# A change to a kernel

A Trainium2 kernel in Tile for eight cores. Each change is traced through the code before it is run; then its result is given, and at the end why.

## The inputs

From the reference program:

~~~python
D_MODEL = 1024
BATCH = 1
SEQ = 256
DEPTH = 2
ATT_HEADS = 8
ATT_KV_HEADS = 2
HEAD_DIM = 64
WINDOW = 128
ATT_BLOCK = 128
ATT_WIDTH = ATT_HEADS * HEAD_DIM
KV_WIDTH = ATT_KV_HEADS * HEAD_DIM
CONV_WIDTH = 512
CONV_K = 3
POOL_SIZES = (2, 4, 8, 16)
POOL_GROUP = 128
POOL_WIDTH = 512
SGU_GROUPS = 4
SGU_CHUNK = 128
SGU_WIDTH = 512
SGU_GROUP = SGU_WIDTH // SGU_GROUPS
N_BRANCH = 4
BRANCH_WIDTH = 512
IN_COLS = ATT_WIDTH + 2 * KV_WIDTH + 3 * CONV_WIDTH + POOL_WIDTH + 2 * SGU_WIDTH + N_BRANCH * D_MODEL
FFN_HIDDEN = 2816
N_EXPERTS = 8
TOP_K = 2
N_DENSE = (DEPTH + 1) // 2
N_MOE = DEPTH // 2
RMS_EPS = 1e-6
NEG_INF = -1e30
kernel_name = "hybrid_gated_multimixer_moe_trunk"
_drawn_inputs = setup_float32
def setup_float32(seed: int = 0) -> dict:
    key = jax.random.key(0)
    ks = jax.random.split(key, 24)
    nrm = lambda k, shape, scale: jax.random.normal(k, shape, jnp.float32) * scale
    gain = lambda k, shape: 1.0 + 0.05 * jax.random.normal(k, shape, jnp.float32)
    return {
        "x": nrm(ks[0], (BATCH, SEQ, D_MODEL), 1.0),
        "ln_mix_g": gain(ks[1], (DEPTH, D_MODEL)),
        "w_in": nrm(ks[2], (DEPTH, D_MODEL, IN_COLS), D_MODEL ** -0.5),
        "attn_sinks": nrm(ks[3], (DEPTH, ATT_HEADS), 1.0),
        "conv_w": nrm(ks[4], (DEPTH, CONV_K, CONV_WIDTH), CONV_K ** -0.5),
        "pool_w": nrm(ks[5], (DEPTH, len(POOL_SIZES), POOL_GROUP, POOL_GROUP), POOL_GROUP ** -0.5),
        "pool_scale": gain(ks[6], (DEPTH, POOL_WIDTH)),
        "sgu_w": nrm(ks[7], (DEPTH, SGU_GROUPS, SGU_CHUNK, SGU_CHUNK), SGU_CHUNK ** -0.5),
        "sgu_b": gain(ks[8], (DEPTH, SGU_GROUPS, SGU_CHUNK)),
        "w_branch": nrm(ks[9], (DEPTH, N_BRANCH, BRANCH_WIDTH, D_MODEL), BRANCH_WIDTH ** -0.5),
        "w_out": nrm(ks[10], (DEPTH, D_MODEL, D_MODEL), D_MODEL ** -0.5),
        "ln_ffn_g": gain(ks[11], (DEPTH, D_MODEL)),
        "dense_w_gate": nrm(ks[12], (N_DENSE, D_MODEL, FFN_HIDDEN), D_MODEL ** -0.5),
        "dense_w_up": nrm(ks[13], (N_DENSE, D_MODEL, FFN_HIDDEN), D_MODEL ** -0.5),
        "dense_w_down": nrm(ks[14], (N_DENSE, FFN_HIDDEN, D_MODEL), FFN_HIDDEN ** -0.5),
        "router_w": nrm(ks[15], (N_MOE, D_MODEL, N_EXPERTS), D_MODEL ** -0.5),
        "router_b": nrm(ks[16], (N_MOE, N_EXPERTS), 0.01),
        "moe_w_gate": nrm(ks[17], (N_MOE, N_EXPERTS, D_MODEL, FFN_HIDDEN), D_MODEL ** -0.5),
        "moe_w_up": nrm(ks[18], (N_MOE, N_EXPERTS, D_MODEL, FFN_HIDDEN), D_MODEL ** -0.5),
        "moe_w_down": nrm(ks[19], (N_MOE, N_EXPERTS, FFN_HIDDEN, D_MODEL), FFN_HIDDEN ** -0.5),
        "ln_final_g": gain(ks[20], (D_MODEL,)),
    }
def setup_float32(seed=0):
    import zlib
    import numpy as np
    out = dict(_drawn_inputs(seed))
    spreads = {}
    factors = {'attn_sinks': 2.871, 'router_b': 6.418}
    for name, (base, spread) in spreads.items():
        noise = np.random.default_rng([zlib.crc32(name.encode()), seed]).standard_normal(out[name].shape)
        drawn = base * np.exp(spread * noise) if base else spread * noise
        out[name] = __import__('jax').numpy.asarray(drawn.astype(out[name].dtype))
    for name, factor in factors.items():
        out[name] = (out[name] * factor).astype(out[name].dtype)
    return out
def setup_inputs():
    return {k: jnp.asarray(v).astype(jnp.bfloat16) for k, v in setup_float32(0).items()}
~~~

## The kernel

This version passes the check below.

~~~python
import ml_dtypes
import numpy as np
import concourse.bass as bass
from concourse import mybir
F32 = mybir.dt.float32
BF = mybir.dt.bfloat16
ALU = mybir.AluOpType
ACTF = mybir.ActivationFunctionType
AX = mybir.AxisListType
D = 1024
S = 256
IN_COLS = 7936
COL_Q, COL_K, COL_V, COL_C, COL_P, COL_U, COL_SV, COL_G = 0, 512, 640, 768, 2304, 2816, 3328, 3840
FH = 352
EH = 2816
NHT = 22
CAP = 96
EPS = 1e-6
ALL = ("core_a", "core_b", "hbm")
PAIR = ("core_a", "core_b")
def input_shard_spec():
    return {
        "attn_sinks": (None, ALL),
        "conv_w": (None, None, ALL),
        "pool_w": (None, PAIR, None, "hbm"),
        "pool_scale": (None, ALL),
        "sgu_w": (None, PAIR, None, None),
        "sgu_b": (None, PAIR, None),
        "w_branch": (None, "hbm", None, PAIR),
        "w_out": (None, None, ALL),
        "ln_ffn_g": (None, ALL),
        "dense_w_gate": (None, None, ALL),
        "dense_w_up": (None, None, ALL),
        "dense_w_down": (None, ALL, None),
        "moe_w_gate": (None, ALL, None, None),
        "moe_w_up": (None, ALL, None, None),
        "moe_w_down": (None, ALL, None, None),
    }
def _tables():
    p = np.arange(128)[:, None]
    f = np.arange(128)[None, :]
    ident = (p == f).astype(np.float32)
    neg = -1e30
    m_prev = np.where(f > p, 0.0, neg)
    m_cur = np.where(f <= p, 0.0, neg)
    amask = np.concatenate([m_cur, m_prev, m_cur], axis=1)
    upper = (p <= f).astype(np.float32)
    strict = (p < f).astype(np.float32)
    tab = np.concatenate([ident, amask, upper, strict], axis=1)
    bands = []
    t = np.arange(256)[None, :]
    s = np.arange(256)[:, None]
    for w in (2, 4, 8, 16):
        cnt = np.minimum(t + 1, w)
        m = ((s <= t) & (s > t - w)) / cnt - (s == t)
        bands.append(np.concatenate([m[:128, :128], m[:128, 128:], m[128:, 128:]], axis=1))
    bands = np.concatenate(bands, axis=1)
    f32 = np.broadcast_to(np.arange(256)[None, :], (128, 256))
    sel = np.concatenate([np.broadcast_to(np.eye(8)[e][None, :], (128, 8)) for e in range(8)], axis=1)
    return (tab.astype(ml_dtypes.bfloat16), bands.astype(ml_dtypes.bfloat16),
            np.ascontiguousarray(f32, dtype=np.float32), np.ascontiguousarray(sel, dtype=np.float32))
def kernel(tc, ins, outs):
    nc = tc.nc
    out = outs[0]
    pe, dve, act, pool_e, sp = nc.tensor, nc.vector, nc.scalar, nc.gpsimd, nc.sync
    pid = sp.partition_id()
    tab_np, bands_np, f32_np, sel_np = _tables()
    tab_d = nc.inline_tensor(tab_np, name="tab_c")
    bands_d = nc.inline_tensor(bands_np, name="bands_c")
    f32_d = nc.inline_tensor(f32_np, name="f32_c")
    sel_d = nc.inline_tensor(sel_np, name="sel_c")
    import contextlib
    es = contextlib.ExitStack()
    ET = mybir.EngineType
    with es:
        cst = es.enter_context(tc.sbuf_pool(name="cst", bufs=1))
        exch = es.enter_context(tc.sbuf_pool(name="exch", bufs=1))
        wts = es.enter_context(tc.sbuf_pool(name="wts", bufs=1))
        wk = es.enter_context(tc.sbuf_pool(name="wk", bufs=1))
        wk2 = es.enter_context(tc.sbuf_pool(name="wk2", bufs=2))
        ps = es.enter_context(tc.psum_pool(name="ps", bufs=1))
        cnt = [0]
        def T(pool, shape, dt=BF, name=None, tag=None, **kw):
            cnt[0] += 1
            nm = f"{name}_{cnt[0]}"
            return pool.tile(shape, dt, name=nm, tag=tag or nm, **kw)
        def mm(dt=F32, shape=None):
            return T(ps, shape or [128, 512], dt, name="mm", tag="mm", bufs=4)
        def sm(dt=F32, shape=None):
            return T(ps, shape or [128, 512], dt, name="sm", tag="sm", bufs=2)
        r_br = T(exch, [128, 8, 256], name="r_br")
        r_mg = T(exch, [128, 2, 8, 256], name="r_mg")
        r_x = T(exch, [128, 8, 256], name="r_x")
        r_st = T(exch, [128, 8, 2], F32, name="r_st")
        r_a2a = T(exch, [128, 8, 256], name="r_a2a")
        r_y = r_mg[:].rearrange("p i r f -> p (i r f)")[:, 0:1024].rearrange("p (r f) -> p r f", r=8)
        r_f = r_br[:]
        AG = dict(repeat="R p f -> S p R f")
        A2A = dict(rearrange="R p S f -> S p R f")
        NSEM = 18
        cc = es.enter_context(tc.collective(replica_groups=[list(range(8))],
                                            shared_outs=[r_br[:], r_mg[:], r_x[:], r_st[:], r_a2a[:]], sems=NSEM))
        nsem = [0]
        es.enter_context(tc.manual_schedule(engines={ET.PE, ET.DVE, ET.Activation, ET.Pool, ET.SP}))
        def send(dst, src, kind):
            sem = cc.sems[nsem[0]]
            nsem[0] += 1
            n = cc.remote_dma_broadcast_einops(dst, src, remote_sem=sem, **kind)
            return sem, n, dst
        def land(tok):
            cc.wait_inc(tok[0], tok[1], acquire=[tok[2]])
        SYNC = mybir.DependencyInfo(mybir.DependencyClass.Sync, mybir.DependencyReason.DATA)
        def load(out_, in_, gate=None):
            i = sp.dma_start(out=out_, in_=in_)
            if gate is not None:
                tc.add_manual_dep(i.ins, gate.ins.name, SYNC, reason="load order")
        def mul(out_, a, b):
            return dve.tensor_tensor(out=out_, in0=a, in1=b, op=ALU.mult)
        XT = 45056 + 19 * 4096
        xin = T(wts, [128, 2, D], name="xin", offset=XT + 4096)
        for b in range(2):
            load(xin[:, b], ins["x"][0, b * 128:b * 128 + 128])
        tab = T(cst, [128, 768], name="tab")
        ident, amask, upper, strict = tab[:, 0:128], tab[:, 128:512], tab[:, 512:640], tab[:, 640:768]
        act.dma_start(out=tab[:], in_=tab_d[:, :])
        gmix = T(cst, [128, 8], name="gmix")
        act.dma_start(out=gmix[:], in_=ins["ln_mix_g"][0].rearrange("(k p) -> p k", p=128),
                      allow_slow_non_contiguous=True)
        ones = T(cst, [128, 128], name="ones")
        dve.memset(ones[:], 1.0)
        onesf = T(cst, [128, 128], F32, name="onesf")
        dve.memset(onesf[:], 1.0)
        identf = T(cst, [128, 128], F32, name="identf")
        W_FFN = 24 * 1024 + 512
        WGU = 22 * 2048
        class MixW:
            pass
        def proj_tiles(w):
            w.w1 = T(wts, [128, 8, 384], name="w1", offset=0)
            w.w2 = T(wts, [128, 8, 256], name="w2", offset=6144)
        def rest_tiles(w):
            w.w3 = T(wts, [128, 8, 2, 256], name="w3", offset=10240)
            w.wb = T(wts, [128, 8, 256], name="wb", offset=18432)
            w.wo = T(wts, [128, 8, 128], name="wo", offset=22528)
        queue = []
        def feed(n, gate=None):
            for _ in range(n):
                queue.pop(0)(gate)
        def load_proj(w, l):
            src = ins["w_in"][l].rearrange("(k p) c -> p k c", p=128)
            def cols(dst, off, n):
                queue.append(lambda gate: load(dst, src[:, :, bass.ds(off, n)], gate))
            cols(w.w1[:, :, 0:64], pid * 64 + COL_Q, 64)
            cols(w.w1[:, :, 128:192], (pid // 4) * 64 + COL_K, 64)
            cols(w.w1[:, :, 64:128], pid * 64 + COL_C, 64)
            cols(w.w1[:, :, 192:256], pid * 64 + (COL_C + 512), 64)
            cols(w.w2[:, :, 0:64], (pid // 4) * 64 + COL_V, 64)
            cols(w.w2[:, :, 64:192], (pid // 2) * 128 + COL_P, 128)
            cols(w.w2[:, :, 192:256], pid * 64 + COL_SV, 64)
            cols(w.w1[:, :, 320:384], pid * 64 + (COL_C + 1024), 64)
            cols(w.w1[:, :, 256:320], pid * 64 + COL_U, 64)
        def load_gates(w, l, j, gate=None):
            src = ins["w_in"][l].rearrange("(k p) c -> p k c", p=128)
            load(w.w3[:, :, j, :],
                 src[:, :, bass.ds((pid % 2) * 2048 + (pid // 2) * 256 + (COL_G + j * 1024), 256)], gate)
        def load_branch(w, l, j, gate=None):
            load(w.wb[64 * j:64 * j + 64], ins["w_branch"][l, j].rearrange("(r p) c -> p r c", p=64), gate)
        def load_out(w, l, gate=None):
            load(w.wo[:], ins["w_out"][l].rearrange("(k p) c -> p k c", p=128), gate)
        mw0 = MixW()
        proj_tiles(mw0)
        rest_tiles(mw0)
        load_proj(mw0, 0)
        feed(9)
        load_gates(mw0, 0, 0)
        load_gates(mw0, 0, 1)
        load_branch(mw0, 0, 0)
        load_branch(mw0, 0, 1)
        load_out(mw0, 0)
        ppid = pool_e.partition_id()
        snk = T(cst, [128, 2], name="snk")
        pool_e.dma_start(out=snk[:], in_=ins["attn_sinks"].rearrange("l h -> h l").broadcast_to([128, 2]),
                         allow_slow_non_contiguous=True)
        convw = T(cst, [128, 2, 3], name="convw")
        pool_e.dma_start(out=convw[64:128], in_=ins["conv_w"].rearrange("l j c -> c l j"),
                         allow_slow_non_contiguous=True)
        sgw = T(cst, [128, 2, 128], name="sgw")
        pool_e.dma_start(out=sgw[:], in_=ins["sgu_w"].rearrange("l g t s -> t (l g) s"))
        sgb = T(cst, [1, 2, 128], name="sgb")
        pool_e.dma_start(out=sgb[:], in_=ins["sgu_b"].rearrange("l g t -> g l t"))
        bands = T(cst, [128, 384], name="bands")
        pool_e.dma_start(out=bands[:], in_=bands_d[:, bass.ds((ppid // 2) * 384, 384)])
        plw = T(cst, [128, 2, 64], name="plw")
        pool_e.dma_start(out=plw[:], in_=ins["pool_w"].rearrange("l g c d -> c (l g) d"))
        pls = T(cst, [64, 2], name="pls")
        pool_e.dma_start(out=pls[:], in_=ins["pool_scale"].rearrange("l c -> c l"), allow_slow_non_contiguous=True)
        xown = T(cst, [128, 2, 128], name="xown")
        gow = T(cst, [128, 4], name="gow")
        sel = T(cst, [128, 8], F32, name="sel")
        rw = T(cst, [128, 8, 8], name="rw")
        rb = T(cst, [128, 8], name="rb")
        gfin = T(cst, [128, 128], name="gfin")
        iota = T(cst, [128, 256], F32, name="iota")
        def late_params(gate):
            load(xown[:], ins["x"][0].rearrange("(b p) d -> p b d", p=128)[:, :, bass.ds(pid * 128, 128)], gate)
            sp.dma_start(out=gow[:, 0:2], in_=ins["ln_ffn_g"].rearrange("l p -> p l"), allow_slow_non_contiguous=True)
            sp.dma_start(out=gow[:, 2:3], in_=ins["ln_mix_g"][1:2].rearrange("l p -> p l")[bass.ds(pid * 128, 128)],
                         allow_slow_non_contiguous=True)
        def router_params(gate):
            load(sel[:], sel_d[:, bass.ds(pid * 8, 8)], gate)
            load(rw[:], ins["router_w"][0].rearrange("(k p) e -> p k e", p=128), gate)
            load(rb[:], ins["router_b"].broadcast_to([128, 8]), gate)
            load(gfin[:], ins["ln_final_g"][None, :][:, bass.ds(pid * 128, 128)].broadcast_to([128, 128]), gate)
            load(iota[:], f32_d[:, :], gate)
        late_params(None)
        negid = T(cst, [128, 128], name="negid")
        iotm = T(cst, [128, 256], F32, name="iotm")
        mhalf = T(cst, [128, 2], F32, name="mhalf")
        pool_e.memset(mhalf[:], -0.5)
        zpad = T(cst, [128, 258], name="zpad")
        pool_e.memset(zpad[:], 0.0)
        scrap = T(ps, [128, 512], F32, name="scrap", tag="scrap")
        def warm(n, after=None):
            for _ in range(n):
                pe.matmul(scrap[:], lhsT=ident, rhs=tab[:, 128:640], start=True, stop=True)
        gmixf = T(cst, [128, 8], F32, name="gmixf")
        dve.tensor_copy(gmixf[:], gmix[:])
        dve.tensor_copy(identf[:], ident)
        ssq = T(cst, [128, 2], F32, name="ssq")
        x0g = T(wts, [128, 8, 256], name="x0g", offset=XT + 8192)
        for b in range(2):
            junk = T(wts, [128, D], name="junk", offset=XT + b * 2048)
            act.activation(junk[:], xin[:, b], ACTF.Square, accum_out=ssq[:, b:b + 1])
        for k in range(0, 8, 2):
            tp = mm(BF, [128, 1024])
            for kk in range(2):
                for b in range(2):
                    pe.transpose(tp[:, kk * 256 + b * 128:kk * 256 + b * 128 + 128],
                                 xin[:, b, (k + kk) * 128:(k + kk + 1) * 128], ident)
            for kk in range(2):
                if kk:
                    act.activation(x0g[:, k + kk], tp[:, kk * 256:kk * 256 + 256], ACTF.Copy,
                                   scale=gmixf[:, k + kk:k + kk + 1])
                else:
                    dve.tensor_scalar(out=x0g[:, k + kk], in0=tp[:, kk * 256:kk * 256 + 256],
                                      scalar1=gmixf[:, k + kk:k + kk + 1], scalar2=None, op0=ALU.mult)
        def make_rstd(ssq_ap, out_=None):
            r = out_ if out_ is not None else T(wk2, [128, 2], F32, name="rstd", tag="rstd")
            dve.tensor_scalar(out=r[:], in0=ssq_ap, scalar1=1.0 / D, scalar2=EPS, op0=ALU.mult, op1=ALU.add)
            pool_e.tensor_tensor(out=r[:], in0=r[:], in1=mhalf[:], op=ALU.pow)
            return r
        def make_rbc(r):
            p = sm()
            for b in range(2):
                dgr = T(wk2, [128, 128], F32, name="dgr", tag="dgr")
                dve.tensor_scalar(out=dgr[:], in0=identf, scalar1=r[:, b:b + 1], scalar2=None, op0=ALU.mult)
                pe.matmul(p[:, b * 128:b * 128 + 128], lhsT=onesf, rhs=dgr[:], start=True, stop=True)
            bc = T(wk2, [128, 256], F32, name="rbc", tag="rbc")
            act.copy(bc[:], p[:, 0:256])
            return bc
        def ssq_landed():
            s_ = T(wk2, [128, 2], F32, name="ssx", tag="ssx")
            dve.tensor_reduce(out=s_[:], in_=r_st[:].rearrange("p r b -> p b r"), axis=AX.X, op=ALU.add)
            return s_
        xres = T(cst, [128, 256], F32, name="xres")
        xresg = T(cst, [128, 256], F32, name="xresg")
        gowf = T(cst, [128, 4], F32, name="gowf")
        hgow = T(cst, [128, 4], F32, name="hgow")
        snkn = T(cst, [128, 2], F32, name="snkn")
        snkf = T(cst, [128, 2], F32, name="snkf")
        plsf = T(cst, [64, 2], F32, name="plsf")
        rbf = T(cst, [128, 8], F32, name="rbf")
        cvf = T(cst, [128, 2, 3], F32, name="cvf")
        diag = []
        wsT = []
        def softmax_consts():
            dve.tensor_copy(snkf[:], snk[:])
            dve.tensor_scalar(out=snkn[:], in0=snk[:], scalar1=-1.0, scalar2=None, op0=ALU.mult)
            dve.tensor_copy(cvf[64:128], convw[64:128])
            for l in range(2):
                dg = T(cst, [128, 3, 64], name="cdiag")
                for j in range(3):
                    pool_e.tensor_scalar(out=dg[64:128, j], in0=tab[64:128, 64:128], scalar1=cvf[64:128, l, j:j + 1],
                                         scalar2=None, op0=ALU.mult)
                diag.append(dg)
        def sgu_consts():
            tp_ = sm(BF, [128, 1024])
            for l in range(2):
                pe.transpose(tp_[:, l * 128:128 + l * 128], sgw[:, l], ident)
            for l in range(2):
                w = T(cst, [128, 128], name="wsT")
                mul(w[:], tp_[:, l * 128:128 + l * 128], upper)
                wsT.append(w)
            dve.tensor_copy(plsf[:], pls[:])
        def residual_consts():
            tp_ = sm(BF, [128, 1024])
            for b in range(2):
                pe.transpose(tp_[:, b * 128:b * 128 + 128], xown[:, b], ident)
            dve.tensor_copy(gowf[:, 0:3], gow[:, 0:3])
            dve.tensor_scalar(out=hgow[:, 0:3], in0=gow[:, 0:3], scalar1=0.5, scalar2=None, op0=ALU.mult)
            dve.tensor_copy(xres[:], tp_[:, 0:256])
            dve.tensor_scalar(out=xresg[:], in0=xres[:], scalar1=gowf[:, 0:1], scalar2=None, op0=ALU.mult)
        def router_consts():
            dve.tensor_copy(rbf[:], rb[:])
            dve.tensor_scalar(out=negid[:], in0=ident, scalar1=-1024.0, scalar2=None, op0=ALU.mult)
            dve.tensor_scalar(out=iotm[:], in0=iota[:], scalar1=-1024.0, scalar2=None, op0=ALU.add)
        def send_stats(sqsrc):
            sq = T(wk, [128, 256], name="sq", tag="sq")
            act.activation(sq[:], sqsrc, ACTF.Square)
            p = sm()
            for b in range(2):
                pe.matmul(p[:, b:b + 1], lhsT=sq[:, b * 128:b * 128 + 128], rhs=ones[:, 0:1], start=True, stop=True)
            st = T(wk, [128, 2], F32, name="st", tag="st")
            gate = dve.tensor_copy(st[:], p[:, 0:2])
            return send(r_st[:], st[:], AG), gate
        def mixer(l, xg, tok, w, first_consts, loads):
            def proj(i):
                p = mm()
                for k in range(8):
                    pe.matmul(p[:, 0:256], lhsT=w.w1[:, k, i * 128:i * 128 + 128], rhs=xg[:, k, :],
                              start=(k == 0), stop=(k == 7))
                return p
            def vproj(b):
                p = mm()
                for k in range(8):
                    pe.matmul(p[:, 0:256], lhsT=xg[:, k, b * 128:b * 128 + 128], rhs=w.w2[:, k, :],
                              start=(k == 0), stop=(k == 7))
                return p
            if tok is None:
                rstd = make_rstd(ssq[:])
                warm(8)
                rbc = make_rbc(rstd)
                softmax_consts()
                p1 = proj(0)
                p2 = proj(1)
            else:
                land(tok[0])
                land(tok[1])
                rstd = make_rstd(ssq_landed()[:])
                p1 = proj(0)
                p2 = proj(1)
                rbc = make_rbc(rstd)
            t1 = T(wk, [128, 256], name="t1", tag="t31")
            t2 = T(wk, [128, 256], name="t2", tag="t32")
            t3 = T(wk, [128, 256], name="t3", tag="t33")
            vps = T(wk, [128, 2, 256], name="vps", tag="vps")
            ybr = T(wk, [128, 4, 2, 256], name="ybr", tag="ybr")
            th = T(wk, [128, 2, 2, 256], name="th", tag="ys")
            gall = T(wk, [128, 2, 2, 256], F32, name="gall", tag="hn")
            mall = T(wk, [128, 2, 2, 256], F32, name="mall", tag="pwT")
            def gates(j):
                p = mm()
                for i in range(2):
                    for k in range(8):
                        pe.matmul(p[:, i * 256:i * 256 + 256], lhsT=w.w3[:, k, j, i * 128:i * 128 + 128],
                                  rhs=xg[:, k, :], start=(k == 0), stop=(k == 7))
                g = gall[:, j]
                for i in range(2):
                    mul(g[:, i], p[:, i * 256:i * 256 + 256], rbc[:])
                act.activation(th[:, j], g, ACTF.Tanh, scale=0.5)
            mul(t1[:], p1[:, 0:256], rbc[:])
            mul(t2[:], p2[:, 0:256], rbc[:])
            pv0 = vproj(0)
            sc = sm()
            pe.matmul(sc[:, 0:384], lhsT=ident, rhs=amask, start=True, stop=False)
            pe.matmul(sc[:, 0:128], lhsT=t1[0:64, 0:128], rhs=t2[0:64, 0:128], start=False, stop=False)
            pe.matmul(sc[:, 128:384], lhsT=t1[0:64, 128:256], rhs=t2[0:64, 0:256], start=False, stop=True)
            act.activation(vps[:, 0], pv0[:, 0:256], ACTF.Copy, scale=rstd[:, 0:1])
            mx = T(wk2, [128, 2], F32, name="mx", tag="mx")
            dve.reduce_max(out=mx[:, 0:1], in_=sc[:, 0:128], axis=AX.X)
            dve.reduce_max(out=mx[:, 1:2], in_=sc[:, 128:384], axis=AX.X)
            nm = T(wk2, [128, 2], F32, name="nm", tag="nm")
            dve.tensor_scalar(out=nm[:], in0=mx[:], scalar1=-0.125, scalar2=snkn[:, l:l + 1], op0=ALU.mult, op1=ALU.min)
            pr = T(wk, [128, 384], name="pr", tag="pr")
            sums = T(wk2, [128, 2], F32, name="sums", tag="sums")
            se = T(wk2, [128, 2], F32, name="se", tag="se")
            act.activation(pr[:, 0:128], sc[:, 0:128], ACTF.Exp, bias=nm[:, 0:1], scale=0.125, accum_out=sums[:, 0:1])
            act.activation(pr[:, 128:384], sc[:, 128:384], ACTF.Exp, bias=nm[:, 1:2], scale=0.125,
                           accum_out=sums[:, 1:2])
            act.activation(se[:], nm[:], ACTF.Exp, bias=snkf[:, l:l + 1], scale=1.0)
            if tok is None:
                sgu_consts()
            p3 = proj(2)
            mul(t3[:], p3[:, 0:256], rbc[:])
            pool_e.tensor_tensor(out=zpad[64:128, 2:258], in0=t2[64:128], in1=t3[64:128], op=ALU.mult)
            pv1 = vproj(1)
            dve.tensor_tensor(out=sums[:], in0=sums[:], in1=se[:], op=ALU.add)
            dve.reciprocal(out=sums[:], in_=sums[:])
            prn = T(wk, [128, 384], name="prn", tag="prn")
            dve.tensor_scalar(out=prn[:, 0:128], in0=pr[:, 0:128], scalar1=sums[:, 0:1], scalar2=None, op0=ALU.mult)
            dve.tensor_scalar(out=prn[:, 128:384], in0=pr[:, 128:384], scalar1=sums[:, 1:2], scalar2=None,
                              op0=ALU.mult)
            act.activation(vps[:, 1], pv1[:, 0:256], ACTF.Copy, scale=rstd[:, 1:2])
            pp = mm()
            pe.matmul(pp[:, 0:128], lhsT=vps[:, 0, 64:192], rhs=bands[:, 0:128], start=True, stop=True)
            pe.matmul(pp[:, 128:256], lhsT=vps[:, 0, 64:192], rhs=bands[:, 128:256], start=True, stop=False)
            pe.matmul(pp[:, 128:256], lhsT=vps[:, 1, 64:192], rhs=bands[:, 256:384], start=False, stop=True)
            pl = T(wk, [128, 256], name="pl", tag="pl")
            act.copy(pl[:], pp[:, 0:256])
            sg = mm()
            for b in range(2):
                pe.matmul(sg[0:64, b * 128:b * 128 + 128], lhsT=vps[:, b, 192:256], rhs=wsT[l][:], start=True,
                          stop=False)
                pe.matmul(sg[0:64, b * 128:b * 128 + 128], lhsT=ones[0:1, 0:64], rhs=sgb[0:1, l], start=False,
                          stop=True)
            tpp = sm(BF, [128, 1024])
            for i in range(3):
                pe.transpose(tpp[:, i * 128:i * 128 + 128], prn[:, i * 128:i * 128 + 128], ident)
            pT = T(wk, [128, 384], name="pT", tag="pT")
            dve.tensor_copy(pT[:], tpp[:, 0:384])
            cp = mm()
            for j in range(3):
                pe.matmul(cp[64:128, 0:256], lhsT=diag[l][64:128, j], rhs=zpad[64:128, j:j + 256],
                          start=(j == 0), stop=(j == 2))
            pq = mm()
            pe.matmul(pq[0:64, 0:256], lhsT=plw[:, l], rhs=pl[:], start=True, stop=True)
            o = sm()
            pe.matmul(o[0:64, 0:128], lhsT=vps[:, 0, 0:64], rhs=pT[:, 0:128], start=True, stop=True)
            pe.matmul(o[0:64, 128:256], lhsT=vps[:, 0, 0:64], rhs=pT[:, 128:256], start=True, stop=False)
            pe.matmul(o[0:64, 128:256], lhsT=vps[:, 1, 0:64], rhs=pT[:, 256:384], start=False, stop=True)
            mul(ybr[64:128, 0, 1], sg[0:64, 0:256], t3[0:64])
            mul(ybr[64:128, 0, 0], cp[64:128, 0:256], t1[64:128])
            act.activation(ybr[0:64, 0, 1], pq[0:64, 0:256], ACTF.Copy, scale=plsf[:, l:l + 1])
            pool_e.tensor_copy(ybr[64:128, 1:4].rearrange("p s n t -> p s (n t)"),
                               ybr[64:128, 0:1].rearrange("p s n t -> p s (n t)").broadcast_to([64, 3, 512]))
            act.copy(ybr[0:64, 0, 0], o[0:64, 0:256])
            last = dve.tensor_copy(ybr[0:64, 1:4].rearrange("p s n t -> p s (n t)"),
                                   ybr[0:64, 0:1].rearrange("p s n t -> p s (n t)").broadcast_to([64, 3, 512]))
            tm = []
            tb = send(r_br[:], ybr[:].rearrange("p s n t -> p (s n) t"), A2A)
            if l == 0:
                proj_tiles(mw1)
                load_proj(mw1, 1)
            feed(loads[0], last)
            for j in range(2):
                gates(j)
            if tok is None:
                residual_consts()
            land(tb)
            for i in range(2):
                ups = [mm(), mm()]
                for r in range(8):
                    for j in range(2):
                        pe.matmul(ups[j][:, 0:256],
                                  lhsT=w.wb[64 * j:64 * j + 64, r, i * 128:i * 128 + 128],
                                  rhs=r_br[64 * j:64 * j + 64, r], start=(r == 0), stop=(r == 7))
                ms = mall[:, i]
                for j in range(2):
                    dve.scalar_tensor_tensor(out=ms[:, j], in0=th[:, j, i], scalar=1.0, in1=ups[j][:, 0:256],
                                             op0=ALU.add, op1=ALU.mult)
                mg = T(wk2, [128, 256], name="mg", tag="mg")
                last = dve.tensor_tensor(out=mg[:], in0=ms[:, 0], in1=ms[:, 1], op=ALU.add)
                tm.append(send(r_mg[:, i], mg[:], AG))
            warm(5)
            feed(loads[1], last)
            p = mm()
            for i in range(2):
                land(tm[i])
                for r in range(8):
                    pe.matmul(p[:, 0:256], lhsT=w.wo[:, 2 * (r // 2) + i], rhs=r_mg[:, i, r],
                              start=(i == 0 and r == 0), stop=(i == 1 and r == 7))
            return p
        def new_x(src, gcol, nextg):
            xs = T(wk, [128, 256], name="xs", tag="xs")
            dve.scalar_tensor_tensor(out=xs[:], in0=src, scalar=hgow[:, gcol:gcol + 1], in1=xresg[:],
                                            op0=ALU.mult, op1=ALU.add)
            tx = send(r_x[:], xs[:], AG)
            dve.scalar_tensor_tensor(out=xres[:], in0=src, scalar=0.5, in1=xres[:], op0=ALU.mult, op1=ALU.add)
            ts, gate = send_stats(xres[:])
            if nextg is not None:
                dve.tensor_scalar(out=xresg[:], in0=xres[:], scalar1=gowf[:, nextg:nextg + 1], scalar2=None,
                                  op0=ALU.mult)
            return xs, tx, ts, gate
        wfg = T(wts, [128, 8, FH], name="wfg", offset=W_FFN)
        wfu = T(wts, [128, 8, FH], name="wfu", offset=W_FFN + 5632)
        wfd = T(wts, [128, 3, D], name="wfd", offset=W_FFN + 11264)
        queue.append(lambda g: load(wfg[:], ins["dense_w_gate"][0].rearrange("(k p) c -> p k c", p=128), g))
        queue.append(lambda g: load(wfu[:], ins["dense_w_up"][0].rearrange("(k p) c -> p k c", p=128), g))
        queue.append(lambda g: load(wfd[:, 0:2], ins["dense_w_down"][0, 0:256].rearrange("(k p) c -> p k c", p=128), g))
        queue.append(lambda g: load(wfd[0:96, 2], ins["dense_w_down"][0, 256:352], g))
        feed(1)
        ORDER = [6, 7, 8, 9, 10, 0, 1, 2, 3, 4, 5]
        wgu, wdn = {}, {}
        def load_gu(c, q):
            t = T(wts, [128, 8, 256], name="wgu", offset=WGU + (c * 2 + q) * 4096)
            wgu[c, q] = t
            src = ins[("moe_w_gate", "moe_w_up")[q]][0, 0].rearrange("(k p) c -> p k c", p=128)
            queue.append(lambda g: load(t[:], src[:, :, c * 256:c * 256 + 256], g))
        def load_dn(c):
            t = T(wts, [128, 2, D], name="wdn", offset=c * 4096)
            wdn[c] = t
            src = ins["moe_w_down"][0, 0, c * 256:c * 256 + 256].rearrange("(k p) c -> p k c", p=128)
            queue.append(lambda g: load(t[:], src, g))
        mw1 = MixW()
        p = mixer(0, x0g, None, mw0, True, (2, 3))
        xs, tx, ts, gate = new_x(p[:, 0:256], 0, 2)
        rest_tiles(mw1)
        feed(7, gate)
        router_params(gate)
        for c in (6, 7):
            for q in range(2):
                load_gu(c, q)
        feed(3, gate)
        land(tx)
        land(ts)
        rstd = make_rstd(ssq_landed()[:])
        act_t = []
        rbc = None
        dacc = [T(ps, [128, 512], F32, name="dacc", tag="y0"), scrap, None, None]
        def ffn_down(h):
            n = 128 if h < 2 else 96
            for j in range(8):
                pe.matmul(dacc[j // 2][:, (j % 2) * 256:(j % 2) * 256 + 256],
                          lhsT=wfd[0:n, h, j * 128:j * 128 + 128], rhs=act_t[h][0:n], start=(h == 0 and j % 2 == 0),
                          stop=(h == 2 and j % 2 == 1))
        for h in range(3):
            n = 128 if h < 2 else 96
            pgu = mm()
            pg, pu = pgu[0:n, 0:256], pgu[0:n, 256:512]
            for dst, wf in ((pg, wfg), (pu, wfu)):
                for k in range(8):
                    pe.matmul(dst, lhsT=wf[:, k, h * 128:h * 128 + n], rhs=r_x[:, k], start=(k == 0), stop=(k == 7))
            if rbc is None:
                rbc = make_rbc(rstd)
            gs = T(wk2, [128, 256], F32, name="gs", tag="gs")
            mul(gs[0:n], pg, rbc[0:n])
            tt = T(wk2, [128, 256], F32, name="tt", tag="mt")
            act.activation(tt[0:n], gs[0:n], ACTF.Tanh, scale=0.5)
            us = T(wk2, [128, 256], F32, name="us", tag="g")
            mul(us[0:n], pu, rbc[0:n])
            dve.scalar_tensor_tensor(out=tt[0:n], in0=tt[0:n], scalar=1.0, in1=gs[0:n], op0=ALU.add, op1=ALU.mult)
            a = T(wk, [128, 256], name="a", tag=f"act{h}")
            mul(a[0:n], tt[0:n], us[0:n])
            act_t.append(a)
        dacc[2:4] = [sm(), sm()]
        for h in range(3):
            ffn_down(h)
        snd = T(wts, [128, 8, 256], name="snd", offset=XT + 4096)
        for j in range(4):
            d_ = snd[:, 2 * j:2 * j + 2].rearrange("p j t -> p (j t)")
            if j % 2:
                gate = act.copy(d_, dacc[j][:])
            else:
                dve.tensor_copy(d_, dacc[j][:])
        ta = send(r_a2a[:], snd[:], A2A)
        warm(5)
        load_gates(mw1, 1, 0, gate)
        land(ta)
        p = mm()
        for r in range(8):
            pe.matmul(p[:, 0:256], lhsT=ident, rhs=r_a2a[:, r], start=(r == 0), stop=(r == 7))
        warm(5)
        xs, tx, ts, gate = new_x(p[:, 0:256], 2, 1)
        load_gates(mw1, 1, 1, gate)
        load_branch(mw1, 1, 0, gate)
        load_branch(mw1, 1, 1, gate)
        load_out(mw1, 1, gate)
        for c in (8, 9, 10):
            for q in range(2):
                load_gu(c, q)
        feed(4, gate)
        router_consts()
        p = mixer(1, r_x, (tx, ts), mw1, False, (2, 1))
        xs, tx, ts, gate = new_x(p[:, 0:256], 1, None)
        load_dn(6)
        load_dn(7)
        for q in range(2):
            load_gu(0, q)
        load_dn(8)
        load_dn(9)
        for c in (1, 2):
            for q in range(2):
                load_gu(c, q)
        load_dn(10)
        load_dn(0)
        for c in (3, 4):
            for q in range(2):
                load_gu(c, q)
        load_dn(1)
        load_dn(2)
        for q in range(2):
            load_gu(5, q)
        for c in (3, 4, 5):
            load_dn(c)
        feed(len(queue), gate)
        xrt = T(wk, [128, 2, 128], F32, name="xrt")
        tpx = sm()
        for b in range(2):
            pe.transpose(tpx[:, b * 128:b * 128 + 128], xres[:, b * 128:b * 128 + 128], identf)
        dve.tensor_copy(xrt[:].rearrange("p b d -> p (b d)"), tpx[:, 0:256])
        land(tx)
        lgp = sm()
        for b in range(2):
            for k in range(8):
                pe.matmul(lgp[:, b * 8:b * 8 + 8], lhsT=r_x[:, k, b * 128:b * 128 + 128], rhs=rw[:, k],
                          start=(k == 0), stop=(k == 7))
        land(ts)
        rstd = T(wk, [128, 2], F32, name="rstdm")
        make_rstd(ssq_landed()[:], rstd)
        hn = T(wk, [128, 2, 8, 128], name="hn")
        for b in range(2):
            tp_ = mm(BF, [128, 1024])
            for k in range(8):
                pe.transpose(tp_[:, k * 128:k * 128 + 128], r_x[:, k, b * 128:b * 128 + 128], ident)
            act.activation(hn[:, b].rearrange("p k d -> p (k d)"), tp_[:], ACTF.Copy, scale=rstd[:, b:b + 1])
        lg = T(wk, [128, 2, 8], F32, name="lg")
        m8 = T(wk, [128, 2, 8], F32, name="m8")
        ix = T(wk, [128, 2, 8], mybir.dt.uint32, name="ix")
        ixf = T(wk, [128, 2, 2], F32, name="ixf")
        msk = T(wk, [128, 2, 8], name="msk")
        oh = T(wk, [128, 2, 8], F32, name="oh")
        cmb = T(wk, [128, 2, 8], F32, name="cmb")
        for b in range(2):
            dve.scalar_tensor_tensor(out=lg[:, b], in0=lgp[:, b * 8:b * 8 + 8], scalar=rstd[:, b:b + 1], in1=rbf[:],
                                     op0=ALU.mult, op1=ALU.add)
        for b in range(2):
            dve.max(out=m8[:, b], in_=lg[:, b])
        for b in range(2):
            dve.max_index(out=ix[:, b], in_max=m8[:, b], in_values=lg[:, b])
        dve.tensor_copy(ixf[:], ix[:, :, 0:2])
        for b in range(2):
            dve.tensor_scalar(out=oh[:, b], in0=iota[:, 0:8], scalar1=ixf[:, b, 0:1], scalar2=None, op0=ALU.is_equal)
        for b in range(2):
            dve.scalar_tensor_tensor(out=msk[:, b], in0=iota[:, 0:8], scalar=ixf[:, b, 1:2], in1=oh[:, b],
                                     op0=ALU.is_equal, op1=ALU.add)
        pos = sm()
        pe.matmul(pos[:, 0:8], lhsT=negid[:], rhs=msk[:, 0], start=True, stop=False)
        pe.matmul(pos[:, 0:8], lhsT=strict, rhs=msk[:, 0], start=False, stop=True)
        pe.matmul(pos[:, 8:16], lhsT=ones[:], rhs=msk[:, 0], start=True, stop=False)
        pe.matmul(pos[:, 8:16], lhsT=negid[:], rhs=msk[:, 1], start=False, stop=False)
        pe.matmul(pos[:, 8:16], lhsT=strict, rhs=msk[:, 1], start=False, stop=True)
        pe.matmul(pos[:, 16:24], lhsT=ones[:], rhs=msk[:, 0], start=True, stop=False)
        pe.matmul(pos[:, 16:24], lhsT=ones[:], rhs=msk[:, 1], start=False, stop=True)
        posw = T(wk, [128, 2, 8], F32, name="posw")
        po = T(wk, [128, 2], F32, name="po")
        for b in range(2):
            dve.scalar_tensor_tensor(out=posw[:, b], in0=pos[:, b * 8:b * 8 + 8], scalar=1.0, in1=sel[:], op0=ALU.mult,
                                     op1=ALU.mult, accum_out=po[:, b:b + 1])
        posm = T(wk, [128, 2, 8], F32, name="posm")
        pb0 = T(wk, [128, 2, CAP], name="pb", tag="pb")
        hg0 = T(wk, [128, 8, CAP], name="hg", tag="hg")
        pwT = T(wk, [128, 2, 8, 128], name="pwT", tag="pwT")
        pws = T(wk, [128, 2, 8, CAP], name="pws", tag="ybr")
        def pick(c0, n, pb):
            for b in range(2):
                dve.tensor_scalar(out=pb[:, b, 0:n], in0=iotm[:, c0:c0 + n], scalar1=po[:, b:b + 1], scalar2=None,
                                  op0=ALU.is_equal)
        def gather_rows(n, pb, hg):
            for k0 in (0, 4):
                q = mm()
                for k in range(4):
                    for b in range(2):
                        pe.matmul(q[:, k * n:k * n + n], lhsT=hn[:, b, k0 + k], rhs=pb[:, b, 0:n], start=(b == 0),
                                  stop=(b == 1))
                dst = hg[:, k0:k0 + 4, 0:n]
                if k0:
                    act.copy(dst, q[:, 0:4 * n].rearrange("p (k n) -> p k n", k=4))
                else:
                    dve.tensor_copy(dst, q[:, 0:4 * n].rearrange("p (k n) -> p k n", k=4))
        def combine_weights():
            dve.tensor_copy(posm[:].rearrange("p b e -> p (b e)"), pos[:, 0:16])
            dm = T(wk, [128, 2], F32, name="dm")
            dve.tensor_tensor(out=dm[:], in0=m8[:, :, 1], in1=m8[:, :, 0], op=ALU.subtract)
            ew = T(wk, [128, 2], F32, name="ew")
            act.activation(ew[:], dm[:], ACTF.Exp)
            w1t = T(wk, [128, 2], F32, name="w1t")
            dve.tensor_scalar(out=w1t[:], in0=ew[:], scalar1=2.0, scalar2=2.0, op0=ALU.mult, op1=ALU.add)
            dve.reciprocal(out=w1t[:], in_=w1t[:])
            mul(ew[:], ew[:], w1t[:])
            for b in range(2):
                dve.tensor_scalar(out=oh[:, b], in0=iota[:, 0:8], scalar1=ixf[:, b, 0:1], scalar2=w1t[:, b:b + 1],
                                  op0=ALU.is_equal, op1=ALU.mult)
                dve.tensor_scalar(out=cmb[:, b], in0=iota[:, 0:8], scalar1=ixf[:, b, 1:2], scalar2=ew[:, b:b + 1],
                                  op0=ALU.is_equal, op1=ALU.mult)
            dve.tensor_tensor(out=cmb[:], in0=cmb[:], in1=oh[:], op=ALU.add)
        def moe_pass(c0, n, hg, ry):
            it = iotm[:, c0:c0 + n]
            y0 = T(ps, [128, 512], F32, name="y0", tag="y0")
            y1 = scrap
            groups = [ORDER[i:i + 2] for i in range(0, 11, 2)]
            def scatter_weights(b):
                for e in range(8):
                    dve.tensor_scalar(out=pws[:, b, e, 0:n], in0=it, scalar1=posm[:, b, e:e + 1],
                                      scalar2=cmb[:, b, e:e + 1], op0=ALU.is_equal, op1=ALU.mult)
            def scatter_t(b):
                tq = sm(BF, [128, 1024])
                for e in range(8):
                    pe.transpose(tq[0:n, e * 128:e * 128 + 128], pws[:, b, e, 0:n], ident)
                act.copy(pwT[0:n, b].rearrange("p e t -> p (e t)"), tq[0:n, :])
            pend = None
            nd = 0
            def down(hts, aa):
                nonlocal nd
                for i, (c, h) in enumerate(hts):
                    for y, o0 in ((y0, 0), (y1, 512)):
                        pe.matmul(y[0:n, :], lhsT=aa[:, i * n:i * n + n], rhs=wdn[c][:, h, o0:o0 + 512],
                                  start=(nd == 0), stop=(nd == NHT - 1))
                    nd += 1
            for gi, grp in enumerate(groups):
                hts = [(c, h) for c in grp for h in range(2)]
                pg, pu = mm(), mm()
                for dst, q in ((pg, 0), (pu, 1)):
                    for i, (c, h) in enumerate(hts):
                        for k in range(8):
                            pe.matmul(dst[:, i * n:i * n + n], lhsT=wgu[c, q][:, k, h * 128:h * 128 + 128],
                                      rhs=hg[:, k, 0:n], start=(k == 0), stop=(k == 7))
                if pend is not None:
                    down(*pend)
                m = len(hts) * n
                tg = T(wk2, [128, 4 * CAP], F32, name="mt", tag="mt")
                act.activation(tg[:, 0:m], pg[:, 0:m], ACTF.Tanh, scale=0.5)
                dve.scalar_tensor_tensor(out=tg[:, 0:m], in0=tg[:, 0:m], scalar=1.0, in1=pg[:, 0:m], op0=ALU.add,
                                         op1=ALU.mult)
                aa = T(wk2, [128, 4 * CAP], name="ma", tag="ma")
                mul(aa[:, 0:m], tg[:, 0:m], pu[:, 0:m])
                pend = (hts, aa)
                if gi in (1, 2):
                    scatter_weights(gi - 1)
                if gi in (2, 3):
                    scatter_t(gi - 2)
            down(*pend)
            ys = T(wk, [128, 8, 128], name="ys", tag="ys")
            act.copy(ys[0:n, 0:4].rearrange("p s d -> p (s d)"), y0[0:n, :])
            dve.tensor_copy(ys[0:n, 4:8].rearrange("p s d -> p (s d)"), y1[0:n, :])
            ty = send(ry[0:n], ys[0:n], A2A)
            land(ty)
            fo = sm()
            for b in range(2):
                for e in range(8):
                    pe.matmul(fo[:, b * 128:b * 128 + 128], lhsT=pwT[0:n, b, e], rhs=ry[0:n, e], start=(e == 0),
                              stop=(e == 7))
            dve.tensor_tensor(out=xrt[:].rearrange("p b d -> p (b d)"), in0=fo[:, 0:256],
                              in1=xrt[:].rearrange("p b d -> p (b d)"), op=ALU.add)
        cmax = T(wk, [128, 1], F32, name="cmax")
        cmaxi = T(wk, [128, 1], mybir.dt.int32, name="cmaxi")
        dve.reduce_max(out=cmax[:], in_=pos[:, 16:24], axis=AX.X)
        dve.tensor_copy(cmaxi[:], cmax[:])
        pick(0, CAP, pb0)
        gather_rows(CAP, pb0, hg0)
        combine_weights()
        cv = nc.values_load(cmaxi[0:1, 0:1])
        with tc.If(cv > CAP):
            for i, c0 in enumerate(range(CAP, S, CAP)):
                n = min(CAP, S - c0)
                pbx = T(wk, [128, 2, CAP], name="pbx", tag="pb")
                pick(c0, n, pbx)
                gather_rows(n, pbx, r_br)
                moe_pass(c0, n, r_br, r_a2a[:].rearrange("p r f -> p (r f)")[:, (i % 2) * 1024:(i % 2) * 1024 + 1024]
                         .rearrange("p (r f) -> p r f", r=8))
        moe_pass(0, CAP, hg0, r_y)
        fst = T(wk, [128, 2], F32, name="fst", tag="st")
        for b in range(2):
            jk = T(wk2, [128, 128], F32, name="jk", tag="g")
            act.activation(jk[:], xrt[:, b], ACTF.Square, accum_out=fst[:, b:b + 1])
        fs = T(wk, [128, 2, 128], name="fs")
        for b in range(2):
            mul(fs[:, b], xrt[:, b], gfin[:])
        ts = send(r_st[:], fst[:], AG)
        tx = send(r_f, fs[:].rearrange("p b d -> p (b d)"), AG)
        land(ts)
        fr = make_rstd(ssq_landed()[:])
        land(tx)
        for b in range(2):
            ob = T(wts, [128, D], name="ob", offset=45056 + b * 2048)
            dve.tensor_scalar(out=ob[:].rearrange("p (r d) -> p r d", r=8), in0=r_f[:, :, b * 128:b * 128 + 128],
                              scalar1=fr[:, b:b + 1], scalar2=None, op0=ALU.mult)
            sp.dma_start(out=out[0, b * 128:b * 128 + 128, :], in_=ob[:])
~~~

## The check

Each version is built for the chip and then run in the instruction-level simulator with its race detector on. The run must end, and the outputs must be finite and agree with the reference within bounds. A version can fail by a data race, a semaphore race, a deadlock, NaN or inf, wrong values, a read of memory that it has not written, or a refusal by the build. The simulator fills memory that was never written with NaN and refuses most reads of bytes that still belong to an earlier tile. Tile gives a tile its slot at its first write; tiles of one tag take their slots in the order in which the code first writes them, while other ready work may be reordered; a deadlock over slots is found when the kernel is built. The race detector takes semaphore waits and drains, with what follows from them, as order. Queue order serves between TensorE's matmuls and transposes, except in the row-tile case below; on another engine it does not order a compute instruction's write after an earlier compute instruction's read, whatever the distance. It also counts as data races, when nothing orders them, two engines on one PSUM bank and 32-partition quadrant, reads included; two matmuls from different row tiles of one tiling mode into one bank and quadrant; and two Pool instructions in which different Q7 cores both read or both write the same 16 partitions, the cores being counted from each operand's start partition. A wait on an engine's compute instruction covers its earlier compute instructions. Most reads of SBUF or PSUM bytes last written under another tensor's name are refused, padding included.

## Change 1, to the kernel above

~~~diff
--- before.py
+++ after.py
@@ -14,7 +14,7 @@
 FH = 352
 EH = 2816
 NHT = 22
-CAP = 96
+CAP = 64
 EPS = 1e-6
 ALL = ("core_a", "core_b", "hbm")
 PAIR = ("core_a", "core_b")
@@ -97,7 +97,7 @@
         r_f = r_br[:]
         AG = dict(repeat="R p f -> S p R f")
         A2A = dict(rearrange="R p S f -> S p R f")
-        NSEM = 18
+        NSEM = 21
         cc = es.enter_context(tc.collective(replica_groups=[list(range(8))],
                                             shared_outs=[r_br[:], r_mg[:], r_x[:], r_st[:], r_a2a[:]], sems=NSEM))
         nsem = [0]
@@ -738,6 +738,26 @@
         pick(0, CAP, pb0)
         gather_rows(CAP, pb0, hg0)
         combine_weights()
+        moe_pass(0, CAP, hg0, r_y)
+        def final_norm():
+            fst = T(wk, [128, 2], F32, name="fst", tag="st")
+            for b in range(2):
+                jk = T(wk2, [128, 128], F32, name="jk", tag="g")
+                act.activation(jk[:], xrt[:, b], ACTF.Square, accum_out=fst[:, b:b + 1])
+            fs = T(wk, [128, 2, 128], name="fs")
+            for b in range(2):
+                mul(fs[:, b], xrt[:, b], gfin[:])
+            ts = send(r_st[:], fst[:], AG)
+            tx = send(r_f, fs[:].rearrange("p b d -> p (b d)"), AG)
+            land(ts)
+            fr = make_rstd(ssq_landed()[:])
+            land(tx)
+            for b in range(2):
+                ob = T(wts, [128, D], name="ob", offset=45056 + b * 2048)
+                dve.tensor_scalar(out=ob[:].rearrange("p (r d) -> p r d", r=8), in0=r_f[:, :, b * 128:b * 128 + 128],
+                                  scalar1=fr[:, b:b + 1], scalar2=None, op0=ALU.mult)
+                sp.dma_start(out=out[0, b * 128:b * 128 + 128, :], in_=ob[:])
+        final_norm()
         cv = nc.values_load(cmaxi[0:1, 0:1])
         with tc.If(cv > CAP):
             for i, c0 in enumerate(range(CAP, S, CAP)):
@@ -747,21 +767,4 @@
                 gather_rows(n, pbx, r_br)
                 moe_pass(c0, n, r_br, r_a2a[:].rearrange("p r f -> p (r f)")[:, (i % 2) * 1024:(i % 2) * 1024 + 1024]
                          .rearrange("p (r f) -> p r f", r=8))
-        moe_pass(0, CAP, hg0, r_y)
-        fst = T(wk, [128, 2], F32, name="fst", tag="st")
-        for b in range(2):
-            jk = T(wk2, [128, 128], F32, name="jk", tag="g")
-            act.activation(jk[:], xrt[:, b], ACTF.Square, accum_out=fst[:, b:b + 1])
-        fs = T(wk, [128, 2, 128], name="fs")
-        for b in range(2):
-            mul(fs[:, b], xrt[:, b], gfin[:])
-        ts = send(r_st[:], fst[:], AG)
-        tx = send(r_f, fs[:].rearrange("p b d -> p (b d)"), AG)
-        land(ts)
-        fr = make_rstd(ssq_landed()[:])
-        land(tx)
-        for b in range(2):
-            ob = T(wts, [128, D], name="ob", offset=45056 + b * 2048)
-            dve.tensor_scalar(out=ob[:].rearrange("p (r d) -> p r d", r=8), in0=r_f[:, :, b * 128:b * 128 + 128],
-                              scalar1=fr[:, b:b + 1], scalar2=None, op0=ALU.mult)
-            sp.dma_start(out=out[0, b * 128:b * 128 + 128, :], in_=ob[:])
+            final_norm()
~~~

### Trace

1. The diff in order.
 - `CAP = 64`: alters `pb0`, `hg0`, `pws`, `tg`, `aa` widths, the loop trips and the `If` threshold.
 - `NSEM = 21`: length of `cc.sems`.
 - `moe_pass(0, CAP, hg0, r_y)` moves ahead of the `If`.
 - `final_norm()` is new: tags `st`, `g`, a fresh `fs`, exchange buffers `r_st` and `r_f` (that is `r_br`), two `ob` tiles in `wts` at byte offsets 45056 and 47104, and the stores to `out`. It is called once before `cv` is loaded.
 - Inside the `If`, after the extra passes, `final_norm()` is called again. The old tail is removed.

2. Semaphore count. Each mixer sends `tb` and two `tm` (6 in all). Each of three `new_x` calls sends `tx` and `ts` (6). `ta` adds 1, giving 13. The base pass adds 1 and the first `final_norm` 2, giving 16. `range(64, 256, 64)` gives c0 = 64, 128, 192, so three extra sends, giving 19, and the second `final_norm` brings 21. Old code: 13 + 2 + 1 + 2 = 18. The counts agree, and each send has its own semaphore.

3. Shapes at n = 64. `gather_rows` fills 4 x 64 = 256 fp32 columns of a bank. `pg` and `pu` take up to 4 x 64 = 256 columns. `tq[0:64, ...]` and `pwT[0:64, ...]` start at partition 0. The extra trips are n = min(64, 192) = 64, min(64, 128) = 64 and min(64, 64) = 64, and cover positions 64 to 255 exactly. `iotm[:, 192:256]` ends at its last column. All legal.

4. Is the `If` taken? `cmax` is the maximum over eight experts of the counts in `pos[:, 16:24]`. Two choices for each of 256 tokens make 512, an average of exactly 64. Unless all eight counts are exactly 64, the maximum exceeds 64. The branch is therefore to be expected in the run, and it is built either way. All cores compute the same counts from `r_x`, so they agree on the branch.

5. Is `r_a2a` overwritten early? Trip i = 0 uses the first half, i = 1 the second, i = 2 the first again, which the old two-trip loop never did. A peer's trip-2 send needs its trip-2 `down` matmuls, which stand on PE behind its trip-1 `fo` matmuls, which follow `land(ty)` of trip 1. This core's trip-1 send follows its own trip-1 `down`, behind its trip-0 `fo` reads on PE, and `act.copy(ys[0:n, 0:4]...)` waits on that PE work. So the read of the first half precedes the second arrival.

6. `r_st` and `r_br` reuse. The first `final_norm` receives into `r_f`, lands, and DVE reads it into `ob`. The extra passes then write `r_br` locally in `gather_rows`, by DVE and ACT. The peer's second send to `r_f` comes after it has landed this core's trip-2 `ys`, whose `down` chain follows this core's last matmul reads of `hg`. `r_st` is read by `ssq_landed` on DVE before the DVE copy of `ys[0:n, 4:8]` that each later send needs. Those chains hold.

7. Working tiles. `pbx` reuses tag `pb`, and `pb0` is last read in `gather_rows(CAP, pb0, hg0)`, before it. `hn`, `po`, `posm`, `cmb` carry tags of their own and stay live. `xrt` is only read by the first `final_norm`, so the additions of later passes remain a valid sum. `fs` has a unique name per call, so the second costs 512 B more per partition.

8. The `ob` tiles. `WGU = 22 * 2048` is 45056. `load_gu` places `wgu[c, q]` at `WGU + (c * 2 + q) * 4096`, and `[128, 8, 256]` in bf16 is 4096 B. So `wgu[0, 0]` holds bytes 45056 to 49151. `ob` for b = 0 holds 45056 to 47103, and for b = 1 it holds 47104 to 49151. Together the pair covers exactly the gate weights of chunk 0. In the old order `ob` came after every `moe_pass`, so `wgu[0, 0]` had no later reader.

9. Is `wgu[0, 0]` read after the first `ob`? `ORDER` is 6, 7, 8, 9, 10, 0, ..., so group gi = 2 is `[10, 0]`, and `pe.matmul(dst..., lhsT=wgu[c, q][:, k, ...])` with c = 0, q = 0 is issued in every `moe_pass`, including all three trips inside the `If`. Those calls stand after the first `final_norm()`. Nothing reloads `wgu[0, 0]`: `load_gu(0, q)` is called once, before the router.

10. How does this fail? `ob` takes its place at its first write, the DVE `tensor_scalar`. That must wait until `wgu[0, 0]` is released, and the release depends on all its accessors, the matmuls inside the `If` included. Those matmuls are written after the first `final_norm`, and their rhs `r_br` is filled in `gather_rows` by a DVE copy and an ACT copy. The DVE copy stands behind the `ob` write on DVE, under `tc.manual_schedule(engines={ET.PE, ET.DVE, ...})`. It also overwrites `r_br`, whose contents the `ob` instructions must read first. So `ob` waits for the matmuls and the matmuls wait for `ob`: a cycle over slots, independent of the data.

11. Could the allocation simply overlap instead? Then the group-2 matmuls would read bytes last written under `ob`, which the simulator refuses. That outcome would need a placement by offset that ignores live tiles, whereas a slot is granted only when it is free.

12. Second `ob` pair against the first: same offsets, so its write waits for the first stores to `out` to finish reading. That also puts the second stores to `out` after the first.

13. Weighing. Semaphores, shapes and exchange reuse close. The certain fault is the first `ob` over `wgu[0, 0]`, which the extra passes still need. Slot waiting makes it a cycle found at build, ahead of any simulated read; a refused stale read is the lesser alternative. The forecast is a deadlock.

Verdict before the run: it deadlocks (chance of passing: 3 in 100).

### Result

The version deadlocked.

~~~text
concourse.bass_interp.DeadlockException: Deadlock detected!
Tile ob_289_1669 (needed by I-1670, InstTensorScalarPtr from kernel.py::757) is waiting for a slot of tag 'ob_289' (without tag= or offset=, a tile's tag is its name) of pool 'wts' (bufs=1); live tiles on the bytes of that tag's free slots: wgu_203_985.
If tiles on the same bytes must be live at the same time, give one of them other bytes, for example with offset= or a larger ring window.
Core 0, ins I-1671, InstDMACopy from kernel.py::759 deadlocked waiting for instruction I-1670, InstTensorScalarPtr from kernel.py::757 to complete in instruction I-1671
Core 0, ins I-1673, InstTensorScalarPtr from kernel.py::757 deadlocked waiting for instruction I-1670, InstTensorScalarPtr from kernel.py::757 to start in instruction I-1673
Core 0, ins I-1674, InstDMACopy from kernel.py::759 deadlocked waiting for instruction I-1673, InstTensorScalarPtr from kernel.py::757 to complete in instruction I-1674
Core 0, ins I-1674, InstDMACopy from kernel.py::759 deadlocked waiting for instruction I-1671, InstDMACopy from kernel.py::759 to start in instruction I-1674
Core 0, ins I-1679, InstTensorLoad from kernel.py::761 deadlocked waiting for instruction I-1673, InstTensorScalarPtr from kernel.py::757 to start in instruction I-1679
Core 0, ins I-1680, InstTensorLoad from kernel.py::761 deadlocked waiting for instruction I-1674, InstDMACopy from kernel.py::759 to start in instruction I-1680
Core 0, ins I-1682, BassTileConditionalBlock from kernel.py::762 deadlocked waiting for instruction I-1670, InstTensorScalarPtr from kernel.py::757 to complete in instruction I-1682
Core 0, ins I-1682, BassTileConditionalBlock from kernel.py::762 deadlocked waiting for instruction I-1671, InstDMACopy from kernel.py::759 to complete in instruction I-1682
Core 0, ins I-1682, BassTileConditionalBlock from kernel.py::762 deadlocked waiting for instruction I-1673, InstTensorScalarPtr from kernel.py::757 to complete in instruction I-1682
[cut]
~~~

## Trying a fix

Step 10 found it: ob_289 is the first `ob` at byte 45056, wgu_203 is `wgu[0, 0]`, and the conditional block I-1682 waits for I-1670. `ob` needs bytes without a later reader; tag "hn" of `wk`, last used by `gall`, supplies them.

~~~diff
--- before.py
+++ after.py
@@ -754,5 +754,5 @@
             land(tx)
             for b in range(2):
-                ob = T(wts, [128, D], name="ob", offset=45056 + b * 2048)
+                ob = T(wk, [128, D], name="ob", tag="hn")
                 dve.tensor_scalar(out=ob[:].rearrange("p (r d) -> p r d", r=8), in0=r_f[:, :, b * 128:b * 128 + 128],
                                   scalar1=fr[:, b:b + 1], scalar2=None, op0=ALU.mult)
~~~

`gall` gave tag "hn" 4096 B and `ob` takes 2048 B, so `wk` does not grow; the router's `hn` has its own numbered tag. The last `gall` dies in the second mixer. With one slot, each `ob` waits only for an earlier store, which also orders both rounds of stores to `out`. The weights stay in place. The remaining risk is a hidden fault of the sends or stores inside the `If`; it looks small. Chance of passing: 82 in 100.

The patched version passed the check.

The run confirms that moving `ob` out of `wts` cures the slot cycle with both `final_norm()` calls kept; the patched version was not run on a chip. It gives up an overlap: the second `ob` of a pair waits for the first one's store. A `[128, 2, D]` tile fills the tag's 4096 B and would avoid that. "each `ob` waits only for an earlier store" is false: the first waits for `gall`, and all need `r_f` and `fr`.

## Why change 1 failed

The message shows the rule at work: a tile waits for its slot while a live tile holds its bytes. Tile keeps a tile live until its last use in program text is done, and uses inside an `If` count whether or not the branch is taken. Here the conditional block that holds those uses waits for `ob` in its turn, which closes the cycle. Before the change, `ob` followed every `moe_pass`, so no reader of the weights came after it and the same `offset=` was safe.

On a chip. The build stops while the instructions are being ordered, so no program exists and nothing reaches a chip.

The trace in hindsight. Steps 8 to 10 decided it, and they hold. The message names the whole conditional block as the waiting unit, which is wider than the matmuls of step 10. It also settles the doubt of step 11: the build waits for the slot and does not lay `ob` over live weights. The counts recount: 21 sends, three extra trips of 64, and the 4096 B overlap. Steps 5 to 7 and 12 were not reached in this version. The patched version passed with the same exchange order, but its `ob` is no longer a `wts` tile; what step 12 says of the stores now rests on the one slot of tag "hn".

To carry over. When a tail that places a tile at a fixed `offset=`, or on a shared tag, is moved ahead of code that ran before it, list every tile on those bytes and look for uses that now come later, inside an `If` too.
